# A change to a kernel

A Trainium2 kernel in raw Bass. Each change is traced through the code before it is run; then its result is given, and at the end why.

## The inputs

From the reference program:

~~~python
D_MODEL = 1024
BATCH = 1
SEQ = 512
DEPTH = 1
CHUNK = 64
EPS = 1e-6
GMLP_BLOCK = 128
GMLP_GROUPS = 4
GMLP_GROUP_DIM = 128
GMLP_WIDTH = GMLP_GROUPS * GMLP_GROUP_DIM
HG_HEADS = 8
HG_DK = 128
HG_DV = D_MODEL // HG_HEADS
HG_WIDTH = HG_HEADS * HG_DK
HG_VWIDTH = HG_HEADS * HG_DV
N_BRANCH = 2
D_FF = 4 * D_MODEL
IN_SPLITS = (GMLP_WIDTH, GMLP_WIDTH, HG_WIDTH, HG_WIDTH, HG_VWIDTH, HG_VWIDTH, D_MODEL, D_MODEL)
IN_COLS = sum(IN_SPLITS)
DEPTH_2 = 2
N_MIXERS = 2
CONV_K = 4
M_INNER = 2 * D_MODEL
M_HEADS = 4
M_DV = M_INNER // M_HEADS
M_DK = M_DV // 2
M_CHUNK = 64
R_WIDTH = 3 * D_MODEL // 2
R_BLOCKS = 8
R_BS = R_WIDTH // R_BLOCKS
LRU_C = 8.0
N_A = (DEPTH_2 + 1) // 2
N_B = DEPTH_2 // 2
_drawn_inputs = setup_inputs
def setup_inputs(seed=0):
    out = dict(first_inputs(seed))
    for name, value in second_inputs(seed + 1).items():
        if name != "x":
            out[name + "_2"] = value
    return out
def setup_inputs(seed=0):
    import zlib
    import numpy as np
    out = dict(_drawn_inputs(seed))
    spreads = {}
    factors = {'gmlp_ln_g': 2.756,
     'gmlp_ln_b': 7.13,
     'm_b_i_2': 64.0,
     'm_skip_2': 3.602,
     'r_b_a_2': 49.057,
     'r_b_x_2': 24.757,
     'gmlp_bs': 2.86,
     'hg_norm_g': 3.04,
     'm_norm_w_2': 3.03}
    for name, (base, spread) in spreads.items():
        noise = np.random.default_rng([zlib.crc32(name.encode()), seed]).standard_normal(out[name].shape)
        drawn = base * np.exp(spread * noise) if base else spread * noise
        out[name] = __import__('jax').numpy.asarray(drawn.astype(out[name].dtype))
    for name, factor in factors.items():
        out[name] = (out[name] * factor).astype(out[name].dtype)
    return out
~~~

## The kernel

This version passes the check below. Parts that the changes do not touch are left out, as marked.

~~~python
from contextlib import ExitStack
import concourse.bass as bass
from concourse import mybir
F32 = mybir.dt.float32
F32R = mybir.dt.float32r
U8 = mybir.dt.uint8
ALU = mybir.AluOpType
ACT = mybir.ActivationFunctionType
P = 128
S = 512
NT = S // P
D = 1024
DT = D // P
EPS = 1e-6
RING = 4
PANEL = 8 * P
# ... lines 17 to 20 left out
HH = 8
# ... lines 22 to 25 left out
JK, JQ = JOBS.index("k"), JOBS.index("q")
# ... lines 27 to 36 left out
RG = 4
RT = 3
RW = 1536
R_TAP = (0, RG - 1)
UP_AT = [0, 1, 2, 5, 3, 4, 6, 7]
# ... lines 42 to 50 stand in the diff
H_P, H_T, H_N = 8, 8, 4
U_P, U_T, U_N = 40, 40, 8
O_P, O_T = 72, 72
F_P, F_T, F_N = 80, 80, 16
M_P, M_NP, M_T, M_NT = 144, 20, 144, 32
# ... lines 56 to 59 left out
def plan_mlstm():
# ... lines 61 to 72 left out
    assert (p, t) == (M_P + MH * M_NP, M_T + MH * M_NT)
    return a_p, a_t, b_p, b_t, d_p, d_t
M_AP, M_AB, M_BP, M_BT, M_DP, M_DT = plan_mlstm()
# ... lines 76 to 116 left out
ROWS = {}
# ... lines 118 to 124 left out
        at = 0
# ... lines 126 to 133 left out
class Steps:
    def __init__(self, eng, sem):
        self.eng, self.sem, self.n = eng, sem, 0
# ... lines 137 to 140 left out
    def loop(self, turns, per, body, first=0):
        start = self.n
        with self.eng.Fori(0, turns) as i:
            self.n = start + i * per
            before = [0]
# ... lines 146 to 149 left out
class Counted:
# ... lines 151 to 156 left out
    def taken(self):
        self.steps.link = self.real
        return self.made
def two_blocks(nc, A, out, stop=None):
    ctx = ExitStack()
    with ctx:
        def sem(name):
            return ctx.enter_context(nc.semaphore(name))
        place = [(nc.sbuf_base + ROW // 2 - 1) // ROW * ROW + ROW // 2]
        def sb(name, shape, dt, at=None):
# ... lines 167 to 179 left out
        w_hi = sb("w_hi", [P, RING, PANEL], F32R)
        w_lo = sb("w_lo", [P, RING, PANEL], F32R)
        xT = sb("xT", [P, DT, S], F32)
        h_hi = sb("h_hi", [P, DT, S], F32R)
        h_lo = sb("h_lo", [P, DT, S], F32R)
        ident = sb("ident", [P, P], F32)
        ones = sb("ones", [P, P], F32)
# ... lines 187 to 193 left out
        sq = sb("sq", [P, 2, S], F32)
        rstd = sb("rstd", [P, S], F32)
        hf = sb("hf", [P, 2, S], F32)
# ... lines 197 to 256 left out
        f_hi = sb("f_hi", [P, FORMS, NC, HALF], F32R, a)
        f_lo = sb("f_lo", [P, FORMS, NC, HALF], F32R, a)
        fr = sb("fr", [P, 2, S], F32, a)
        ff = sb("ff", [P, 2, S], F32, a)
# ... lines 261 to 333 left out
        at = SHEET_ROWS[2]
# ... lines 335 to 349 left out
        bank = [ctx.enter_context(nc.psum_tensor(f"bank{b}", [P, S], F32)) for b in range(8)]
# ... lines 351 to 353 left out
        panel_done = [sem(f"panel_done{s}") for s in range(RING)]
        taken = [sem(f"taken{b}") for b in range(RING)]
# ... lines 356 to 371 left out
        sq_made = sem("sq_made")
        sq_used = sem("sq_used")
        ss_done = sem("ss_done")
        rstd_made = sem("rstd_made")
        hi_made = sem("hi_made")
        h_made = sem("h_made")
# ... lines 378 to 408 left out
        f_made = sem("f_made")
        ft_made = sem("ft_made")
        fthi_made = sem("fthi_made")
        s_made = sem("s_made")
        sum_hi = sem("sum_hi")
        sum_lo_dve = sem("sum_lo_dve")
# ... lines 415 to 420 stand in the diff
        ss2_done = sem("ss2_done")
        r1_made = sem("r1_made")
        v_made = sem("v_made")
        r2_made = sem("r2_made")
# ... lines 425 to 487 left out
        def panel_split(eng, p, i=0, per=0):
            eng.wait_ge(lo_ready[p % RING], p // RING + 1 + i * (per // RING))
        def upper_split(eng, p, i=0, per=0):
            eng.wait_ge(hi_ready[p % RING], p // RING + 1 + i * (per // RING))
        def tile_full(eng, p, i=0, per=0):
            eng.wait_ge(panel_done[p % RING], p // RING + 1 + i * (per // RING))
        def tile_taken(eng, t, i=0, per=0):
            eng.wait_ge(taken[t % RING], t // RING + 1 + i * (per // RING))
# ... lines 496 to 500 left out
        def both_gains(j):
            return cols[:, 0, BOTH_AT + j:BOTH_AT + j + 1]
        def col(name, j, n=P):
            sheet, at, _ = ROWS[name]
            return cols[0:n, sheet, at + j:at + j + 1]
        @block.sync
        def _(sp):
# ... lines 508 to 510 left out
            def rows(sheets_, loaded):
                for name, (sheet, at, n) in ROWS.items():
                    if sheet in sheets_:
                        src = A[name]
                        while len(src.shape) > 1:
                            src = src.rearrange("a b -> (a b)") if len(src.shape) == 2 else src.rearrange(
# ... lines 517 to 545 left out
            def ups(i):
# ... lines 547 to 549 left out
                for at in range(U_N):
                    n = next(n for n in range(U_N) if up_at(i, n) == at)
                    src, col0, kt = parts[n % 4]
# ... lines 553 to 639 left out
        def _(pool):
# ... lines 641 to 669 left out
            QP = PANEL // PIECES
            def lower(s, part, full):
                return pool.tensor_tensor(w_lo[:, s, part], full, w_hi[:, s, part].bitcast(F32), ALU.subtract)
            def panel_lower(s, i, at):
                pool.wait_ge(hi_ready[s], i + at)
                for q in range(PIECES):
                    part = slice(q * QP, (q + 1) * QP)
                    ins = lower(s, part, raw[:, s, part])
                ins.then_inc(lo_ready[s], 1)
            def pair_lower(i, c):
# ... lines 680 to 682 left out
                for q in range(PIECES):
                    part = slice(q * QP, (q + 1) * QP)
                    ins = lower(0, part, raw[:, one, part])
# ... lines 686 to 688 left out
                for q in range(PIECES):
                    part = slice(q * QP, (q + 1) * QP)
                    ins = lower(2, part, sums[:, part])
# ... lines 692 to 694 left out
                for q in range(2):
                    part = slice(q * QP, (q + 1) * QP)
                    ins = lower(3, part, raw[:, two, S + q * QP:S + (q + 1) * QP])
# ... lines 698 to 710 left out
        def _(pe):
# ... lines 712 to 740 left out
            def bank_ready(t, i=0, per=0):
                if t >= RING:
                    pe.wait_ge(taken[t % RING], t // RING + i * (per // RING))
            def dense(p, t, i=0, per=0, per_t=None, hi=h_hi, lo=h_lo, kt=8, need=None, width=1, between=None):
                for e in range(width):
                    bank_ready(t + e, i, per if per_t is None else per_t)
                products(p, [bank[(t + e) % RING][:] for e in range(width)], hi, lo, kt, i, per, need, between)
            def normed(n):
                return lambda k: pe.wait_ge(h_made, DT * n + k + 1)
# ... lines 750 to 814 left out
            def head_levels(i):
                def free(b, n):
                    aux_released(pe, b, AUX_H[b] + n, i, H_AUX[b])
# ... lines 818 to 835 left out
                for m in range(2, NMASK):
# ... lines 837 to 840 left out
                    pe.wait_ge(qk_made, i * NJ + JOBS.index(h) + 1)
                    for n in range(NT):
                        c = slice(n * P, n * P + (64 if h == 64 else P))
                        right = qk[:, m - 2, n * P:(n + 1) * P].rearrange("p (b two t) -> p b two t", two=2,
# ... lines 845 to 874 left out
            def head_sum(i):
                aux_released(pe, 7, AUX_H[7] + 2, i, H_AUX[7])
                pe.wait_ge(hsq_made, i + 1)
                pe.matmul(bank[7][:], ones[:], hsq, start=True, stop=True).then_inc(hss_done, 1)
            def up(i, n):
# ... lines 880 to 883 left out
                hi, lo = {1: (ya_hi, ya_lo), 3: (o_hi, o_lo)}.get(n % 4, (h_hi, h_lo))
                at = up_at(i, n)
                dense(U_P + at, U_T + at, i, U_N, hi=hi, lo=lo, kt=4 if n % 4 == 1 else 8)
# ... lines 887 to 911 left out
            with pe.Fori(0, DT // 2 - 1) as i:
                for n in range(U_N):
                    up(i + 1, n)
            for j in range(DT):
                dense(O_P + j, O_T + j, hi=mix_hi, lo=mix_lo,
                      need=(lambda k: pe.wait_ge(mix_made, k + 2)) if j == 0 else None)
# ... lines 918 to 924 stand in the diff
                    if first and e == 0:
                        added_sums(1)
                if first:
                    aux_released(pe, 5, AUX_N1[5])
                    aux_released(pe, 6, AUX_N1[6])
                for c in range(NC):
# ... lines 931 to 961 stand in the diff
                        mm = pe.matmul(dst, w_lo[:, s, at], f_hi[:, form, k, :], start=False, stop=(k == NC - 1),
                                       skip_group_check=True)
                    mm.then_inc(turn_done, 1)
            ffn(0, first=True)
            with pe.Fori(0, 3) as i:
                ffn(i + 1)
            spans = [(0, 0, 4), (512, 1, 5), (896, 2, 6), (1152, 3, 6)]
            def score_bank(n):
                return bank[[4, 5, 6, 6][n]], [0, 0, 0, 256][n]
# ... lines 971 to 977 stand in the diff
                for k in range(DT):
                    pe.matmul(bank[5][0:8, :], wg_hi[:, k, :], h_hi[:, k, :], start=(k == 0), stop=False)
                    pe.matmul(bank[5][0:8, :], wg_hi[:, k, :], h_lo[:, k, :], start=False, stop=False)
                    mm = pe.matmul(bank[5][0:8, :], wg_lo[:, k, :], h_hi[:, k, :], start=False, stop=(k == DT - 1))
# ... lines 982 to 992 left out
            def casts(i):
                aux_released(pe, 7, AUX_M[7] + i * M_AUX[7])
                pe.wait_ge(gates_formed, 4)
                rows = sel[:, i, :]
# ... lines 997 to 1008 stand in the diff
                        gate_rows()
                    if i == 0 and e == 3:
                        forget_rows()
                    if i == 0 and e == 6:
                        turn_b()
            def m_attend(i):
                def free(b, n):
                    aux_released(pe, b, AUX_M[b] + n + i * M_AUX[b])
                p0, t0 = M_BP[i], M_BT[i]
                for z in range(2):
                    dense(p0 + z, t0 + 2 * z, hi=xc_hi, lo=xc_lo, kt=4, width=2,
                          need=(lambda k: pe.wait_ge(xcs_made, i * MT + (k + 1))) if z == 0 else None)
                    if i == 0 and z == 0:
                        casts(0)
                for z in range(2):
                    p = p0 + 2 + z
                    panel_split(pe, p)
                    if z == 0:
                        pe.wait_ge(xm_made, (i + 1) * MT)
                    for n in range(NT):
                        if z == 0:
                            bank_ready(t0 + 4 + n)
                        dst = bank[(t0 + 4 + n) % RING][:]
                        c = slice(n * P, (n + 1) * P)
                        for k in range(2 * z, 2 * z + 2):
                            wh = w_hi[:, p % RING, (k - 2 * z) * S:(k - 2 * z + 1) * S]
                            wl = w_lo[:, p % RING, (k - 2 * z) * S:(k - 2 * z + 1) * S]
# ... lines 1036 to 1041 left out
                    mm.then_inc(panel_done[p % RING], 1)
                    if z == 0:
# ... lines 1044 to 1046 left out
                        free(4, 0)
# ... lines 1048 to 1088 left out
                def mean():
                    free(5, 2)
                    pe.wait_ge(hsum_made, (i + 1) * (MT - 1))
                    pe.matmul(bank[5][:], ones_m[:], rstd[:], start=True, stop=True).then_inc(mean_done, 1)
# ... lines 1093 to 1128 left out
            def m_output(i):
                for e in range(4):
                    dense(M_DP[i] + e, M_DT[i] + 2 * e, hi=my_hi, lo=my_lo, kt=4, width=2,
                          need=(lambda k: pe.wait_ge(ys_made, i * MT + (k + 1))) if e == 0 else None)
# ... lines 1133 to 1190 left out
            def r_output(i, ahead=None):
                for e in range(4):
# ... lines 1193 to 1197 left out
                    else:
                        dense(R_OP[i] + e, R_OT[i] + 2 * e, hi=hi, lo=lo, kt=RT, width=2,
                              need=(lambda k: pe.wait_ge(rys_made, RT * i + k + 1)) if e == 0 else None)
# ... lines 1201 to 1254 left out
        def _(act):
# ... lines 1256 to 1264 left out
            def scale_upper(j, gain):
                act.activation(h_hi[:, j, :], xT[:, j, :], ACT.Identity, scale=gain).then_inc(hi_made, 1)
            def scaled_upper(n, j, gain):
                scale_upper(j, gain)
                square(n, j)
# ... lines 1270 to 1359 left out
            def head_z(i):
# ... lines 1361 to 1363 left out
                act.activation(zo, bank[(H_T + 3) % RING][:], ACT.Silu).then_inc(taken[(H_T + 3) % RING], 1)
# ... lines 1365 to 1367 left out
            def head_kT(i):
# ... lines 1369 to 1372 left out
                act.sem_inc(kT_made, 1)
            def head_square(i):
                act.wait_ge(av_done, i + 1)
                act.activation(hsq, bank[6][:], ACT.Square).then_inc(hsq_made, 1)
            def head_root(i):
                act.wait_ge(hss_done, i + 1)
                act.activation(hrs, bank[7][:], ACT.Ln, bias=eps, scale=1.0 / P).then_inc(aux_free[7], 1)
                act.wait_ge(aux_free[7], AUX_H[7] + 3 + i * H_AUX[7])
                act.activation(hrs, hrs, ACT.Exp, scale=-0.5).then_inc(hrs_made, 1)
# ... lines 1382 to 1387 left out
            act.activation(qq, bank[(H_T + 1) % RING][:].rearrange("p (n t) -> p n t", t=P), ACT.Silu)\
               .then_inc(taken[(H_T + 1) % RING], 1)
# ... lines 1390 to 1412 left out
            last = HH - 1
            head_kT(last)
            head_square(last)
            def ups(i):
                for e in range(2):
                    for z in range(2):
                        n = 4 * e + 2 * z
                        p, q = up_at(i, n), up_at(i, n + 1)
                        first = isinstance(i, int) and n == 0
                        tile_full(act, U_P + p, i, U_N)
                        if not first:
                            upper(U_P + n + 4, i, U_N)
                        act.activation(sg[:, z, :], bank[(U_T + p) % RING][:], ACT.Sigmoid)\
                           .then_inc(taken[(U_T + p) % RING], 1)
                        tile_full(act, U_P + q, i, U_N)
                        upper(U_P + n + 5, i, U_N)
                        if first:
                            head_root(last)
                            head_upper(last)
# ... lines 1432 to 1439 left out
            link(act.activation(ctmp, ctmp, ACT.Exp, scale=-1.0))
            act.activation(ctmp, ctmp, ACT.Ln, bias=1.0).then_inc(c8_made, 1)
            for j in range(DT):
                tile_full(act, O_P + j)
                upper(O_P + j + 4)
                tile_taken(act, O_T + j)
# ... lines 1446 to 1469 stand in the diff
            def ffn(i, first=False, last=False):
                def squared(e):
                    c, z = e // 2, e % 2
                    tile_taken(act, F_T + e, i, F_N)
                    if c:
                        act.wait_ge(f_made, i * (5 * NC) + 5 * c)
                    act.activation(ff[:, z, :], fr[:, z, :], ACT.Square).then_inc(ff_made, 1)
                    if z == 0:
                        act.activation(f_hi[:, 0, c, :], fr[:, 0, 0:HALF], ACT.Square).then_inc(fhi_made, 1)
                        act.wait_ge(ft_made, i * (3 * NC) + (3 * c + 1))
                        act.activation(f_hi[:, 3, c, :], ft[:, 0, :], ACT.Copy).then_inc(fthi_made, 1)
                    else:
                        act.activation(f_hi[:, 1:3, c, :], fr[:, 1, :].rearrange("p (a s) -> p a s", a=2),
                                       ACT.Square).then_inc(fhi_made, 1)
                        act.wait_ge(ft_made, i * (3 * NC) + (3 * c + 2))
                        act.activation(f_hi[:, 4, c, :], ft[:, 1, :], ACT.Copy).then_inc(fthi_made, 1)
                        act.wait_ge(ft_made, i * (3 * NC) + (3 * c + 3))
                        act.activation(f_hi[:, 5:7, c, :], ft[:, 2:4, :], ACT.Copy).then_inc(fthi_made, 1)
                for e in range(4):
                    tile_full(act, F_P + e, i, F_N)
                    upper(F_P + e + 4, i, F_N)
                    if first and e == 0:
                        root_sums(1)
                    squared(e)
                pair_upper(i, 0, lambda panel: squared(4 + panel))
                for c in range(NC):
                    if c + 1 < NC:
# ... lines 1497 to 1513 stand in the diff
            act.wait_ge(gates_loaded, 48)
# ... lines 1515 to 1520 stand in the diff
            def conv_out(i, c):
                act.wait_ge(conv_made, i * MT + (c + 1))
                act.activation(xc[:, c, :], xc[:, c, :], ACT.Silu).then_inc(xc_made, 1)
                act.wait_ge(xc_made, i * MT + (c + 1))
                act.activation(xc_hi[:, c, :], xc[:, c, :], ACT.Copy).then_inc(xchi_made, 1)
            def m_xm(i, c):
                tile_taken(act, M_AB[i] + c)
                act.activation(xm_hi[:, c, :], xm[:, c, PAD:], ACT.Copy).then_inc(xmhi_made, 1)
            def m_o(i, c):
                tile_taken(act, M_AB[i] + 4 + c)
                act.activation(og[:, c, :], og[:, c, :], ACT.Sigmoid).then_inc(o_made, 1)
            def m_casts(i):
                act.wait_ge(m_cast, i + 1)
                act.activation(enm, bank[7][:], ACT.Exp, scale=-1.0).then_inc(aux_free[7], 1)
                act.wait_ge(r_cast, i + 1)
                act.activation(nr, bank[5][:], ACT.Copy).then_inc(aux_free[5], 1)
            def first_root():
                act.wait_ge(ss_done, SUM_TURN[2])
                act.activation(rstd[:], bank[4][:], ACT.Ln, bias=eps, scale=1.0 / D).then_inc(aux_free[4], 1)
                act.wait_ge(aux_free[4], NORM_AUX[2] + 1)
                act.activation(sq[:, 0, :], rstd[:], ACT.Exp, scale=-1.0).then_inc(r1_made, 1)
                act.activation(rstd[:], rstd[:], ACT.Exp, scale=-0.5).then_inc(r1_made, 1)
            def second_root():
                act.wait_ge(v_made, 1)
                link(act.activation(hf[:, 1, :], hf[:, 1, :], ACT.Ln, bias=eps, scale=1.0 / D))
                act.activation(hf[:, 1, :], hf[:, 1, :], ACT.Exp, scale=-0.5).then_inc(r2_made, 1)
# ... lines 1547 to 1549 left out
            def gates_soft():
# ... lines 1551 to 1554 left out
                link(act.activation(gt[:], gt[:], ACT.Exp, scale=-1.0))
                act.activation(gt[:], gt[:], ACT.Ln, bias=1.0).then_inc(gates_act, 1)
            def m_first():
                p = M_AP[0]
# ... lines 1559 to 1611 left out
            def m_attend(i):
                p0, t0 = M_BP[i], M_BT[i]
                for z, dst in ((0, mq), (1, mk)):
                    follow(p0 + z)
                    for e in range(MQ):
                        t = t0 + 2 * z + e
                        act.activation(dst[:, e, :], bank[t % RING][:], ACT.Copy,
                                       scale=1.0 / 16 if z == 0 else 1.0).then_inc(taken[t % RING], 1)
# ... lines 1620 to 1696 left out
            def r_inputs(i):
                for c in range(RT):
# ... lines 1699 to 1701 left out
                    if i in R_TAP:
# ... lines 1703 to 1706 left out
                        act.activation(rc[:, c, :], xr[:, c, 1:1 + S], ACT.Identity, bias=col("r_conv_b_2", f),
                                       scale=r_tap(0, f)).then_inc(tap_made, 1)
# ... lines 1709 to 1783 left out
            def half_root(half):
                act.wait_ge(ss_done, SUM_TURN[4] + half)
                act.activation(r_tok[:, 2 * half:2 * half + 2], bank[2 + half][:, 0:2], ACT.Sqrt, bias=eps,
                               scale=1.0 / D).then_inc(ss_read, 1)
# ... lines 1788 to 1806 left out
        def _(dve):
# ... lines 1808 to 1812 left out
            def scale_lower(n, j, gain):
                dve.wait_ge(hi_made, DT * n + j + 1)
                dve.scalar_tensor_tensor(h_lo[:, j, :], xT[:, j, :], gain, h_hi[:, j, :].bitcast(F32),
                                         ALU.mult, ALU.subtract).then_inc(h_made, 1)
# ... lines 1817 to 1819 left out
            def add_square(n, j):
                dve.wait_ge(sq_made, DT * (n - 1) + j + 1)
                if j == 1:
                    dve.tensor_tensor(rstd[:], sq[:, 0, :], sq[:, 1, :], ALU.add).then_inc(sq_used, 2)
                elif j >= 2:
                    dve.wait_ge(sq_used, DT * (n - 1) + j)
                    dve.tensor_tensor(rstd[:], rstd[:], sq[:, j % 2, :], ALU.add).then_inc(sq_used, 1)
# ... lines 1827 to 1901 left out
            def head_prepare(i):
# ... lines 1903 to 1927 left out
                def weigh(j):
# ... lines 1929 to 1942 left out
                    else:
# ... lines 1944 to 1948 left out
                        k1, _ = halves(kk[:], h)
# ... lines 1950 to 1956 left out
            def head_masks(i):
                turns = 0
# ... lines 1959 to 1978 left out
                for m in range(2, NMASK):
# ... lines 1980 to 1985 left out
                    src = bank[b][0:rows, at:at + 256].rearrange("p (nb t) -> p nb t", t=h)
                    mask = mask4[0:rows, m, :].rearrange("p (nb t) -> p nb t", t=h)
                    turn()
                    ins = dve.copy_predicated(dst, mask, src)
# ... lines 1990 to 2061 left out
            dve.sem_inc(c8_made, 1)
            link(dve.tensor_tensor(cols[:, 0, BOTH_AT:BOTH_AT + DT], cols[:, 0, ROWS["final_norm"][1]:ROWS["final_norm"][1] + DT],
                                   cols[:, 0, ROWS["ln_g_2"][1]:ROWS["ln_g_2"][1] + DT], ALU.mult))
            dve.sem_inc(gains_made, 1)
# ... lines 2066 to 2069 left out
            def weight_sums(i, c):
                n = c % NC
                one, two = raw[:, 2 * n % RING, :], raw[:, (2 * n + 1) % RING, :]
                to = ss[:, n % 2]
                base_s = 4 * c
                p = F_P + 8 + 2 * n
                def first():
                    panel_loaded(dve, p, i, F_N)
                    panel_loaded(dve, p + 1, i, F_N)
                    if c > 1 or not isinstance(i, int) or i > 0:
                        dve.wait_ge(sum_lo_pool, i * (2 * NC) + (2 * c - 2))
                    dve.tensor_tensor(to[:, 1, :], two[:, 0:S], two[:, S:2 * S], ALU.add).then_inc(s_made, 1)
                def second():
                    dve.tensor_tensor(to[:, 2, :], one[:, 0:S], two[:, 0:S], ALU.subtract).then_inc(s_made, 1)
                def third():
                    dve.wait_ge(s_made, i * (4 * NC) + (base_s + 1))
                    dve.tensor_tensor(to[:, 0, :], to[:, 1, :], one[:, 0:S], ALU.subtract).then_inc(s_made, 1)
                def fourth():
                    dve.wait_ge(s_made, i * (4 * NC) + (base_s + 3))
                    dve.tensor_tensor(to[:, 3, :], one[:, S:2 * S], to[:, 0, :], ALU.subtract).then_inc(s_made, 1)
                def lower(half):
                    dve.wait_ge(sum_hi, i * (2 * NC) + (2 * c + 1))
                    part = slice(half * S, (half + 1) * S)
                    dve.tensor_tensor(w_lo[:, 1, part], to[:, half, :], w_hi[:, 1, part].bitcast(F32),
                                      ALU.subtract).then_inc(sum_lo_dve, 1)
                return first, second, third, fourth, lower
            def ffn(i, last=False):
                def halves_of(ap):
                    return ap.rearrange("p (a s) -> p a s", a=2)
                def relu(e):
# ... lines 2100 to 2102 left out
                    dve.scalar_tensor_tensor(fr[:, e % 2, :], bank[(F_T + e) % RING][:], 0.0, rstd[:], ALU.max,
                                             ALU.mult).then_inc(taken[(F_T + e) % RING], 1)
                def forms(e):
                    c, z = e // 2, e % 2
                    dve.wait_ge(ff_made, i * DT + (e + 1))
                    if z == 0:
                        dve.tensor_tensor(ft[:, 0, :], ff[:, 0, HALF:S], ff[:, 0, 0:HALF], ALU.subtract)\
                           .then_inc(ft_made, 1)
                        dve.wait_ge(fhi_made, i * DT + (e + 1))
                        dve.tensor_tensor(f_lo[:, 0, c, :], ff[:, 0, 0:HALF], f_hi[:, 0, c, :].bitcast(F32),
                                          ALU.subtract).then_inc(f_made, 1)
                        dve.wait_ge(fthi_made, i * (3 * NC) + (3 * c + 1))
                        dve.tensor_tensor(f_lo[:, 3, c, :], ft[:, 0, :], f_hi[:, 3, c, :].bitcast(F32),
                                          ALU.subtract).then_inc(f_made, 1)
                    else:
                        dve.wait_ge(ft_made, i * (3 * NC) + (3 * c + 1))
                        dve.tensor_tensor(ft[:, 1, :], ff[:, 1, HALF:S], ft[:, 0, :], ALU.subtract)\
                           .then_inc(ft_made, 1)
                        dve.wait_ge(fhi_made, i * DT + (e + 1))
                        dve.tensor_tensor(f_lo[:, 1:3, c, :], halves_of(ff[:, 1, :]),
                                          f_hi[:, 1:3, c, :].bitcast(F32), ALU.subtract).then_inc(f_made, 1)
                        dve.tensor_tensor(ft[:, 2, :], ff[:, 1, HALF:S], ff[:, 0, HALF:S], ALU.subtract)
                        dve.wait_ge(ft_made, i * (3 * NC) + (3 * c + 2))
                        dve.tensor_tensor(ft[:, 3, :], ff[:, 1, 0:HALF], ft[:, 1, :], ALU.subtract)\
                           .then_inc(ft_made, 1)
                        dve.wait_ge(fthi_made, i * (3 * NC) + (3 * c + 2))
                        dve.tensor_tensor(f_lo[:, 4, c, :], ft[:, 1, :], f_hi[:, 4, c, :].bitcast(F32),
                                          ALU.subtract).then_inc(f_made, 1)
                        dve.wait_ge(fthi_made, i * (3 * NC) + (3 * c + 3))
                        dve.tensor_tensor(f_lo[:, 5:7, c, :], ft[:, 2:4, :], f_hi[:, 5:7, c, :].bitcast(F32),
                                          ALU.subtract).then_inc(f_made, 1)
                first, second, third, fourth, lower = weight_sums(i, 0)
                for e in range(8):
                    relu(e)
                    forms(e)
                    if e == 4:
                        first()
                        second()
                        third()
                        fourth()
# ... lines 2143 to 2208 stand in the diff
            dve.tensor_tensor(wg_lo[:], wg[:], wg_hi[:].bitcast(F32), ALU.subtract).then_inc(gates_formed, 1)
            dve.memset(mst2[:].bitcast(F32), 0.0)
            link(dve.memset(rneg2[:].bitcast(F32), 0.0))
            ffn(3, last=True)
            def first_sums():
                dve.wait_ge(r1_made, 1)
                dve.wait_ge(ss2_done, 1)
                dve.tensor_tensor(hf[:, 1, :], bank[7][:], sq[:, 0, :], ALU.mult).then_inc(aux_free[7], 1)
                dve.wait_ge(aux_free[7], AUX_N2[7] + 1)
                dve.sem_inc(v_made, 1)
            def both_roots():
                dve.wait_ge(r1_made, 2)
                dve.wait_ge(r2_made, 1)
                dve.tensor_tensor(r12[:], rstd[:], hf[:, 1, :], ALU.mult).then_inc(rstd_made, 1)
                dve.wait_ge(rstd_made, 3)
            def gate_rows():
# ... lines 2225 to 2227 left out
                dve.sem_inc(gates_formed, 1)
            def gates_b():
                dve.wait_ge(gates_act, 2)
                link(dve.scalar_tensor_tensor(gf[:], gf[:], 0.0, gt[:], ALU.min, ALU.subtract))
                link(dve.tensor_tensor_scan(gF[:], gone[:], gf[:], 0.0, ALU.mult, ALU.add))
                dve.tensor_tensor(gb[:], gi[:], gF[:], ALU.subtract).then_inc(gates_formed, 1)
                dve.wait_ge(gates_formed, 3)
            def gates_m():
                link(dve.tensor_tensor_scan(gr[:], gb[:], gb[:], 0.0, ALU.max, ALU.max))
                dve.tensor_tensor(gF[:], gr[:], gF[:], ALU.add)
# ... lines 2238 to 2243 left out
                dve.sem_inc(gates_formed, 1)
# ... lines 2245 to 2250 left out
                    dve.scalar_tensor_tensor(xT[:, j, :], xT[:, j, :], col("final_norm", j), rstd[:], ALU.mult,
                                             ALU.mult)
# ... lines 2253 to 2260 left out
            def m_xm(i, c):
                tile_full(dve, M_AP[i] + c)
                dve.tensor_tensor(xm[:, c, PAD:], bank[(M_AB[i] + c) % RING][:], r12[:], ALU.mult)\
                   .then_inc(taken[(M_AB[i] + c) % RING], 1)
            def m_conv(i, c):
# ... lines 2266 to 2273 left out
                dve.scalar_tensor_tensor(xc[:, c, :], xm[:, c, 4:4 + S], tap(3),
                                         xc[:, c, :], ALU.mult, ALU.add).then_inc(conv_made, 1)
# ... lines 2276 to 2278 left out
            def m_o(i, c):
                tile_full(dve, M_AP[i] + 4 + c)
                dve.tensor_tensor(og[:, c, :], bank[(M_AB[i] + 4 + c) % RING][:], r12[:], ALU.mult)\
                   .then_inc(taken[(M_AB[i] + 4 + c) % RING], 1)
            def m_first():
                dve.wait_ge(sq2_used, DT)
# ... lines 2285 to 2665 left out
~~~

## The check

Each version is built for the chip and then run in the instruction-level simulator with its race detector on. The run must end, and the outputs must be finite and agree with the reference within bounds. A version can fail by a data race, a semaphore race, a deadlock, NaN or inf, wrong values, a read of memory that it has not written, or a refusal by the build. The simulator fills memory that was never written with NaN and refuses most reads of bytes that still belong to an earlier tile. The race detector takes semaphore waits and drains, with what follows from them, as order. Queue order serves between TensorE's matmuls and transposes, except in the row-tile case below; on another engine it does not order a compute instruction's write after an earlier compute instruction's read, whatever the distance. It also counts as data races, when nothing orders them, two engines on one PSUM bank and 32-partition quadrant, reads included; two matmuls from different row tiles of one tiling mode into one bank and quadrant; and two Pool instructions in which different Q7 cores both read or both write the same 16 partitions, the cores being counted from each operand's start partition. A wait on an engine's compute instruction covers its earlier compute instructions. Most reads of SBUF or PSUM bytes last written under another tensor's name are refused, padding included.

## Change 1, to the kernel above

~~~diff
--- before.py
+++ after.py
@@ -42,9 +42,20 @@
 HALF = S // 2
 FORMS = 7
 NC = 4
-TURNS = [(0, 0, 0), (0, 1, 1), (1, 0, 4), (1, 1, 3), (2, 0, 5), (2, 1, 2), (3, 0, 6)]
-REGION = [0, 2, 0, 1, 0, 1, 0]
+TURNS = {"p1": (0, 0, 0), "p2": (0, 1, 1), "p6": (1, 0, 4), "p5": (1, 1, 3), "p7": (2, 0, 5), "p3": (2, 1, 2),
+         "p4": (3, 0, 6)}
+REGION = {"p1": 0, "p2": 2, "p6": 0, "p5": 1, "p7": 0, "p3": 1, "p4": 0}
+FIRST_PAIR = ["p1", "p5", "p2", "p6", "p3", "p7", "p4"]
+NEXT_PAIR = ["p1", "p2", "p6", "p5", "p7", "p3", "p4"]
 CHAIN = 5
+def turns(c):
+    return NEXT_PAIR if c else FIRST_PAIR
+def turn_at(c, name):
+    return turns(c).index(name) + 1
+def region(c, name):
+    return 2 if c == 0 and name == "p4" else REGION[name]
+def panel_turns(c):
+    return [max(turn_at(c, n) for n in turns(c) if TURNS[n][0] == s) for s in range(4)]
 def ff_tile(n):
     return n % 2 * NC + n // 2
 G_P, G_T = 0, 0
@@ -415,6 +426,7 @@
         sum_lo_pool = sem("sum_lo_pool")
         turn_done = sem("turn_done")
         chain = sem("chain")
+        drained = sem("drained")
         gains_made = sem("gains_made")
         sq2_made = sem("sq2_made")
         sq2_used = sem("sq2_used")
@@ -918,7 +930,8 @@
             def added_sums(n):
                 aux_released(pe, 4, NORM_AUX[n])
                 pe.wait_ge(sq_used, DT * n)
-                pe.matmul(bank[4][:], ones[:], rstd[:], start=True, stop=True).then_inc(ss_done, 1)
+                pe.matmul(bank[4][:], ones[:], hf[:, 0, :] if n == 2 else rstd[:], start=True,
+                          stop=True).then_inc(ss_done, 1)
             def ffn(i, first=False):
                 for e in range(8):
                     dense(F_P + e, F_T + e, i, F_N, need=normed(1) if first and e == 0 else None)
@@ -931,31 +944,39 @@
                     pair(i, c)
             def pair(i, c):
                 p, t = F_P + 8 + 2 * c, F_T + 8 + c // 2 * RING + c % 2
-                for n, (s, half, form) in enumerate(TURNS):
-                    dst = bank[[c % 2, 2 + c % 2, 5 + c % 2][REGION[n]]][:, 0:HALF]
-                    if n == 0:
+                def read(n):
+                    pe.wait_ge(chain, i * (CHAIN * NC) + (CHAIN * c + n))
+                def formed(n, k):
+                    if c == 0:
+                        pe.wait_ge(f_made, i * (5 * NC) + (5 * k + n))
+                for name in turns(c):
+                    s, half, form = TURNS[name]
+                    r = region(c, name)
+                    dst = bank[[c % 2, 2 + c % 2, 5 + c % 2][r]][:, 0:HALF]
+                    if name == "p1":
                         bank_ready(t, i, F_N)
                         panel_split(pe, p, i, F_N)
-                    elif n == 2:
+                    elif name == "p6":
                         pe.wait_ge(sum_lo_dve, i * (2 * NC) + (2 * c + 1))
-                        pe.wait_ge(chain, i * (CHAIN * NC) + (CHAIN * c + 1))
-                    elif n == 3:
+                        read(1)
+                    elif name == "p5":
                         bank_ready(t + 2, i, F_N)
                         pe.wait_ge(sum_lo_dve, i * (2 * NC) + (2 * c + 2))
-                    elif n == 4:
+                    elif name == "p7":
                         pe.wait_ge(sum_lo_pool, i * (2 * NC) + (2 * c + 1))
-                        pe.wait_ge(chain, i * (CHAIN * NC) + (CHAIN * c + 3))
-                    elif n == 5:
+                        read(3 if c else 4)
+                    elif name == "p3":
                         pe.wait_ge(sum_lo_pool, i * (2 * NC) + (2 * c + 2))
-                        pe.wait_ge(chain, i * (CHAIN * NC) + (CHAIN * c + 4))
-                    elif n == 6:
+                        read(4 if c else 2)
+                    elif name == "p4":
                         panel_split(pe, p + 1, i, F_N)
-                        pe.wait_ge(chain, i * (CHAIN * NC) + (CHAIN * c + 5))
+                        read(5 if c else 3)
                     for k in range(NC):
-                        if c == 0 and n in (0, 1, 2, 4):
-                            pe.wait_ge(f_made, i * (5 * NC) + (5 * k + {0: 1, 1: 3, 2: 4, 4: 5}[n]))
+                        if name in ("p1", "p5", "p2", "p6", "p7"):
+                            formed({"p1": 1, "p5": 2, "p2": 3, "p6": 4, "p7": 5}[name], k)
                         at = slice(half * S + k * P, half * S + (k + 1) * P)
-                        pe.matmul(dst, w_hi[:, s, at], f_hi[:, form, k, :], start=(k == 0 and n in (0, 1, 3)),
+                        pe.matmul(dst, w_hi[:, s, at], f_hi[:, form, k, :],
+                                  start=(k == 0 and (name in ("p1", "p2", "p5") or r == 2)),
                                   stop=False, skip_group_check=True)
                         pe.matmul(dst, w_hi[:, s, at], f_lo[:, form, k, :], start=False, stop=False,
                                   skip_group_check=True)
@@ -971,7 +992,7 @@
             def second_sums():
                 aux_released(pe, 7, AUX_N2[7])
                 pe.wait_ge(sq2_used, DT)
-                pe.matmul(bank[7][:], ones[:], hf[:, 0, :], start=True, stop=True).then_inc(ss2_done, 1)
+                pe.matmul(bank[7][:], ones[:], hf[:, 1, :], start=True, stop=True).then_inc(ss2_done, 1)
             def gate_rows():
                 aux_released(pe, 5, AUX_MP[5])
                 pe.wait_ge(gates_formed, 1)
@@ -997,12 +1018,29 @@
                 pe.matmul(bank[7][:], rows, mst2[:], start=True, stop=True).then_inc(m_cast, 1)
                 aux_released(pe, 5, AUX_M[5] + i * M_AUX[5])
                 pe.matmul(bank[5][:], rows, rneg2[:], start=True, stop=True).then_inc(r_cast, 1)
+            def first_panel(p, t):
+                bank_ready(t)
+                dst, s = bank[t % RING][:], p % RING
+                upper_split(pe, p)
+                for k in range(DT):
+                    pe.wait_ge(hi_made, DT * 2 + k + 1)
+                    pe.matmul(dst, w_hi[:, s, k * P:(k + 1) * P], h_hi[:, k, :], start=(k == 0), stop=False)
+                panel_split(pe, p)
+                for k in range(DT):
+                    pe.matmul(dst, w_lo[:, s, k * P:(k + 1) * P], h_hi[:, k, :], start=False, stop=False)
+                for k in range(DT):
+                    pe.wait_ge(h_made, DT * 2 + k + 1)
+                    mm = pe.matmul(dst, w_hi[:, s, k * P:(k + 1) * P], h_lo[:, k, :], start=False, stop=(k == DT - 1))
+                mm.then_inc(panel_done[s], 1)
             def m_inputs(i):
                 for e in range(8):
-                    dense(M_AP[i] + e, M_AB[i] + e, need=normed(2) if i == 0 and e == 0 else None)
+                    if i == 0 and e == 0:
+                        first_panel(M_AP[0], M_AB[0])
+                    else:
+                        dense(M_AP[i] + e, M_AB[i] + e)
                     if i and e == 3:
                         casts(i)
-                    if i == 0 and e == 0:
+                    if i == 0 and e == 1:
                         added_sums(2)
                         second_sums()
                     if i == 0 and e == 2:
@@ -1446,24 +1484,24 @@
                 scaled_upper(1, j, col("norm_ffn", j))
             def pair_upper(i, c, before=None):
                 p = F_P + 8 + 2 * c
-                def free(turns, panel):
+                def free(panel):
                     if c:
-                        act.wait_ge(turn_done, i * (FORMS * NC) + (FORMS * (c - 1) + turns))
+                        act.wait_ge(turn_done, i * (FORMS * NC) + (FORMS * (c - 1) + panel_turns(c - 1)[panel]))
                     else:
                         tile_full(act, F_P + 4 + panel, i, F_N)
                         if before:
                             before(panel)
                 sums = ss[:, c % 2].rearrange("p a c -> p (a c)")
-                free(2, 0)
+                free(0)
                 panel_loaded(act, p, i, F_N)
                 act.activation(w_hi[:, 0, :], raw[:, p % RING, :], ACT.Copy).then_inc(hi_ready[p % RING], 1)
-                free(4, 1)
+                free(1)
                 act.wait_ge(s_made, i * (4 * NC) + (4 * c + 3))
                 act.activation(w_hi[:, 1, :], sums[:, 0:2 * S], ACT.Copy).then_inc(sum_hi, 1)
-                free(6, 2)
+                free(2)
                 act.wait_ge(s_made, i * (4 * NC) + (4 * c + 4))
                 act.activation(w_hi[:, 2, :], sums[:, 2 * S:4 * S], ACT.Copy).then_inc(sum_hi, 1)
-                free(7, 3)
+                free(3)
                 panel_loaded(act, p + 1, i, F_N)
                 act.activation(w_hi[:, 3, 0:S], raw[:, (p + 1) % RING, S:2 * S], ACT.Copy)\
                    .then_inc(hi_ready[(p + 1) % RING], 1)
@@ -1497,17 +1535,22 @@
                         pair_upper(i, c + 1)
                     else:
                         for panel in range(RING):
-                            act.wait_ge(turn_done, i * (FORMS * NC) + (FORMS * c + [2, 4, 6, 7][panel]))
+                            act.wait_ge(turn_done, i * (FORMS * NC) + (FORMS * c + panel_turns(c)[panel]))
                             act.sem_inc(panel_done[panel], 2)
                             upper(F_P + F_N + panel, i, F_N)
                     if last:
                         for e, at in ((2 * c, 2), (2 * c + 1, 0)):
                             tile_taken(act, F_T + 8 + c // 2 * RING + at + c % 2, i, F_N)
-                            scaled_upper(2, e, both_gains(e))
-                            if e >= 2:
-                                act.wait_ge(sq2_used, e - 1)
-                            act.activation(ff[:, e % 2, :], xT[:, e, :], ACT.Square,
-                                           scale=col("final_norm", e)).then_inc(sq2_made, 1)
+                            scale_upper(e, both_gains(e))
+                        for e in [(0, 1), (2, 3), (4,), (5, 6, 7)][c]:
+                            both_squares(e)
+            def both_squares(e):
+                to = ff if e % 2 else sq
+                if e >= 2:
+                    act.wait_ge(sq2_used, e - 1)
+                act.activation(to[:, 0, :], xT[:, e, :], ACT.Square).then_inc(sq2_made, 1)
+                act.activation(to[:, 1, :], xT[:, e, :], ACT.Square,
+                               scale=col("final_norm", e)).then_inc(sq2_made, 1)
             ffn(0, first=True)
             act.wait_ge(gains_made, 1)
             steps.loop(2, 0, ffn, 1)
@@ -1515,6 +1558,7 @@
             act.activation(wg_hi[:].rearrange("p k c -> p (k c)"), wg[:].rearrange("p k c -> p (k c)"),
                            ACT.Copy).then_inc(gates_act, 1)
             ffn(3, last=True)
+            act.sem_inc(sq_made, DT)
             def follow(p):
                 tile_full(act, p)
                 upper(p + RING)
@@ -2143,66 +2187,77 @@
                     if e == 6:
                         lower(0)
                         lower(1)
-                def spread(e):
-                    scale_lower(2, e, both_gains(e))
-                    yield
-                    add_square(2, e)
-                    yield
-                    dve.wait_ge(sq2_made, e + 1)
+                def add_squares(e):
+                    dve.wait_ge(sq2_made, 2 * (e + 1))
                     if e == 1:
-                        dve.tensor_tensor(hf[:, 0, :], ff[:, 0, :], ff[:, 1, :], ALU.add).then_inc(sq2_used, 2)
+                        dve.tensor_tensor(hf[:], sq[:], ff[:], ALU.add).then_inc(sq2_used, 2)
                     elif e >= 2:
                         dve.wait_ge(sq2_used, e)
-                        dve.tensor_tensor(hf[:, 0, :], hf[:, 0, :], ff[:, e % 2, :], ALU.add).then_inc(sq2_used, 1)
-                    yield
-                def tiles(c):
-                    for e in (2 * c, 2 * c + 1):
-                        yield from spread(e)
+                        dve.tensor_tensor(hf[:], hf[:], (ff if e % 2 else sq)[:], ALU.add).then_inc(sq2_used, 1)
                 for c in range(NC):
                     r1, r2, r3 = bank[c % 2], bank[2 + c % 2], bank[5 + c % 2]
                     x1, x2 = xT[:, 2 * c, :], xT[:, 2 * c + 1, :]
-                    at = FORMS * c
-                    behind = tiles(c - 1) if last and c else iter(())
-                    def add(n, x, src, op, sem_):
-                        dve.wait_ge(turn_done, i * (FORMS * NC) + (at + n))
-                        dve.tensor_tensor(x, x, src[:, 0:HALF], op).then_inc(sem_, 1)
-                    def added(n):
-                        dve.wait_ge(chain, i * (CHAIN * NC) + (CHAIN * c + n))
-                    if c + 1 < NC:
-                        first, second, third, fourth, lower = weight_sums(i, c + 1)
-                    more = c + 1 < NC
-                    add(1, x1[:, 0:HALF], r1, ALU.add, chain)
-                    if more:
-                        first()
-                    next(behind, None)
-                    added(1)
-                    add(2, x1[:, 0:HALF], r3, ALU.add, chain)
-                    if more:
-                        second()
-                    next(behind, None)
-                    add(3, x1[:, HALF:S], r1, ALU.add, chain)
-                    if more:
-                        third()
-                    next(behind, None)
-                    add(4, x2[:, HALF:S], r2, ALU.add, chain)
-                    if more:
-                        fourth()
-                    next(behind, None)
-                    added(4)
-                    add(5, x2[:, HALF:S], r1, ALU.add, chain)
-                    if more:
-                        lower(0)
-                    next(behind, None)
-                    added(3)
-                    add(6, x1[:, HALF:S], r2, ALU.add, taken[2 + c % 2])
-                    if more:
-                        lower(1)
-                    next(behind, None)
-                    add(7, x2[:, 0:HALF], r1, ALU.add, taken[c % 2])
-                    added(5)
+                    left, right = slice(0, HALF), slice(HALF, S)
+                    work = list(weight_sums(i, c + 1)) if c + 1 < NC else []
+                    lower = work.pop() if work else None
+                    reads = [0]
+                    def add(name, x, src, op, frees=None, before=0):
+                        if before:
+                            dve.wait_ge(chain, i * (CHAIN * NC) + (CHAIN * c + before))
+                        dve.wait_ge(turn_done, i * (FORMS * NC) + (FORMS * c + turn_at(c, name)))
+                        ins = dve.tensor_tensor(x, x, src[:, left], op)
+                        if frees is None:
+                            reads[0] += 1
+                            ins.then_inc(chain, 1)
+                        else:
+                            ins.then_inc(frees, 1)
+                    def behind(n):
+                        if n < 4 and work:
+                            work[n]()
+                        elif lower and n < 6:
+                            lower(n - 4)
+                        elif last and c == NC - 1:
+                            scale_lower(2, n, both_gains(n))
+                        elif last and c and n == 6:
+                            add_squares(c)
+                    if c == 0:
+                        add("p1", x1[:, left], r1, ALU.add)
+                        behind(0)
+                        add("p5", x2[:, right], r2, ALU.add)
+                        behind(1)
+                        add("p2", x1[:, left], r3, ALU.add, before=1)
+                        behind(2)
+                        add("p6", x1[:, right], r1, ALU.add)
+                        behind(3)
+                        add("p3", x1[:, right], r2, ALU.add, taken[2 + c % 2], before=4)
+                        behind(4)
+                        add("p7", x2[:, left], r1, ALU.add, drained)
+                        add("p7", x2[:, right], r1, ALU.add, before=2)
+                        behind(5)
+                        dve.wait_ge(drained, i + 1)
+                        add("p4", x2[:, left], r3, ALU.add, taken[c % 2], before=5)
+                        behind(6)
+                    else:
+                        add("p1", x1[:, left], r1, ALU.add)
+                        behind(0)
+                        add("p2", x1[:, left], r3, ALU.add, before=1)
+                        behind(1)
+                        add("p6", x1[:, right], r1, ALU.add)
+                        behind(2)
+                        add("p5", x2[:, right], r2, ALU.add)
+                        behind(3)
+                        add("p7", x2[:, right], r1, ALU.add, before=4)
+                        behind(4)
+                        add("p3", x1[:, right], r2, ALU.add, taken[2 + c % 2], before=3)
+                        behind(5)
+                        add("p4", x2[:, left], r1, ALU.add, taken[c % 2], before=5)
+                        behind(6)
+                    assert reads[0] == CHAIN
                 if last:
-                    for _ in tiles(NC - 1):
-                        pass
+                    scale_lower(2, DT - 1, both_gains(DT - 1))
+                    for e in range(3, DT):
+                        add_squares(e)
+                    dve.sem_inc(sq_used, DT)
             ffn(0)
             steps.loop(2, 0, ffn, 1)
             dve.wait_ge(gates_act, 1)
~~~

### Trace

1. The hunks, in the order of the diff.
 - Tables: `TURNS` and `REGION` become dicts. `FIRST_PAIR` orders the turns for c=0 and `NEXT_PAIR` for the rest; helpers `turn_at`, `region` and `panel_turns` are added.
 - New semaphore `drained`.
 - PE `added_sums`: for n=2 it reads `hf[:, 0, :]` in place of `rstd`, into bank 4.
 - PE `pair`: new turn order, chain thresholds, `f_made` waits and start flags; banks c%2, 2+c%2, 5+c%2.
 - PE `second_sums`: reads `hf[:, 1, :]`, into bank 7.
 - PE `first_panel`/`m_inputs`: the first panel waits on `hi_made`, then `lo_ready`, then `h_made`; the sums move to e==1.
 - ACT `pair_upper`: thresholds come from `panel_turns`.
 - ACT tail: `scale_upper` plus `both_squares` into `sq` and `ff`; `act.sem_inc(sq_made, DT)`.
 - DVE tail: `add_squares` into `hf`, a new order of adds, and `dve.sem_inc(sq_used, DT)`.

2. Turn numbers. For c=0, p1=1, p5=2, p2=3, p6=4, p3=5, p7=6, p4=7. `panel_turns(0)` is [3,4,6,7]: panel 0 is p1/p2, panel 1 is p5/p6, panel 2 is p3/p7, panel 3 is p4. For c>0 it is [2,4,6,7], the old literals. ACT overwrites `w_hi[:, 0]` for c=1 only after turn 3, which is the last read by p2. This closes.

3. Chain for c=0. DVE increments: p1 1, p5 2, p2 3, p6 4, second p7 read 5. p3 goes to `taken[2]`, the first p7 read to `drained`, p4 to `taken[0]`. `reads[0]` is 5, equal to `CHAIN`.
 - p6 rewrites bank 0 after `read(1)`, the p1 read. p3 rewrites bank 2 after `read(2)`, the p5 read. p7 rewrites bank 0 after `read(4)`, the p6 read. p4 rewrites bank 5 after `read(3)`, the p2 read.
 - For c>0 the order is p1 1, p2 2, p6 3, p5 4, p7 5, with PE reads 1, 3, 4, 5, as before.
 No PE write meets a DVE read in one bank.

4. Is bank 5 free for c=2, now that p4 of c=0 sits there? For c=2, t=80+8+4+0=92, so `bank_ready` waits `taken[0]` >= 23. Tile 88 makes that count, and its increment rides on the p4 read of bank 5. The same wait covers the two p7 reads of bank 0, because the p4 add waits on `drained` and on chain 5. Closed.

5. Sums and accumulation. For c=0, x2 left gets r1 = p1+p6+p7 and then r3 = p4; formerly it got one sum of the four. x1 right gets p1+p6, then p5+p3; x2 right gets p5, then p1+p6+p7. The values agree. p4 starts afresh through `r == 2`, and its bank's p2 value has already been read. p6, p7 and p3 have no start, so by the Trainium skill's PSUM page they accumulate where p1 or p5 set the bits. p1 and p5 start in different banks, so neither clears the other.

6. In-place adds on DVE: x1 left waits chain 1; x1 right waits 4 (c=0) or 3; x2 right waits 2 or 4; x2 left for c=0 waits `drained` at i+1. `drained` gains one per ffn, reaching 4 at i=3. Each threshold names the preceding write.

7. `f_made` for c=0: form 0 is 1, form 3 is 2, forms 1:3 are 3, form 4 is 4, forms 5:7 are 5. `formed` gives p1 1, p5 2, p2 3, p6 4, p7 5. p3 (form 2) follows p2 and p4 (form 6) follows p7 in TensorE program order. For k=3, p5 waits for 17, which is forms(6) on DVE; `sum_lo_dve` comes just after, at e==6. Neither depends on PE turns. Closed.

8. Could `behind` stall? `work` keeps four functions after `pop`, so n=0..3 are the sums and n=4,5 the lowers. In c=0, `lower(0)` follows the p3 add and waits `sum_hi` 3 (i=0), which needs turns 3 and 4 and the third sum from `behind(2)`. Turn 4 needs only chain 1, already given. No cycle.

9. Last ffn, squares. ACT does e=0,1 at c=0, 2,3 at c=1, 4 at c=2, 5..7 at c=3. DVE does `add_squares(1)` at the end of c=1, `add_squares(2)` at the end of c=2, and 3..7 at the tail. After add e, `sq2_used` is e+1. ACT e waits e-1, so e=2 and 3 wait for add 1, e=4 for add 2 and e=5 for add 3. Add 3 follows `scale_lower(2, 7)`, whose `hi_made` 24 comes from `scale_upper(7)`, issued before `both_squares(5)`. `sq2_made` at add e must be 2(e+1); add 1 needs 4, given at c=0. Nothing waits in a circle, and `sq`/`ff` are not rewritten before being read. The final `sq2_used` is 8.

10. `first_panel`: w_hi times h_hi waits `hi_ready` and `hi_made` 17..24; w_lo waits `lo_ready`; h_lo waits `h_made` 17..24. `scale_upper` and `scale_lower` run j=0..7 in order, so the counts match the tiles. `panel_done` rises on the final matmul. Moving the sums behind e==1 needs panel M_AP[0]+1, whose uppers `upper(F_P + F_N + panel)` are issued in the ffn tail. Closed as far as printed; ACT's `m_first` is left out.

11. Who orders `hf[:, 0, :]` before PE reads it? The last writer is `add_squares(7)`: `dve.tensor_tensor(hf[:], hf[:], (ff if e % 2 else sq)[:], ALU.add).then_inc(sq2_used, 1)`. It raises `sq2_used` to 8 on completion. The reader, `added_sums(2)`, waits `pe.wait_ge(sq_used, DT * n)`, which is 16. Norm 1 left `sq_used` at 8, and the other 8 come from the bare `dve.sem_inc(sq_used, DT)` after the loop. Between the last add and that increment DVE waits on nothing. `add_squares(7)` itself waits only for `sq2_used` 7, which is add 6.

12. Does the bare increment stand for completion? The Trainium skill's PSUM page says that semaphore operations run on the sequencer, which waits for earlier instructions to be dispatched and not to complete; for a standalone barrier it puts the increment on a drain. The kernel's own lines wait first: `dve.wait_ge(aux_free[7], AUX_N2[7] + 1)` stands before `dve.sem_inc(v_made, 1)`. The new tail has no such wait, so the increment can be seen with add 7 still writing.

13. Does another path order the read? PE's `h_made` 24 comes from `scale_lower(2, 7)`, issued before adds 3..7. The ring waits of panel e==1 concern weights and tiles. `second_sums` does wait `sq2_used` >= 8, but it is issued after `added_sums(2)`. The bank 4 wait concerns an earlier use of that bank. No printed wait covers add 7.

14. Remaining places. `hf[:, 1, :]` in `second_sums` is covered by `sq2_used`, and `first_sums` overwrites it after `ss2_done`. The `sq_made` increment is bookkeeping with no data behind it. `first_root` writes `sq[:, 0, :]` after `ss_done`, which inherits the same weak order against add 6, but add 6 is covered because DVE waited for it before add 7 and the increment.

15. The turn reordering and the bank handoffs hold. The fault that stands is PE's read of `hf[:, 0, :]` against DVE's last add, signalled by an increment that does not wait for it. The forecast is a data race on `hf`. The remaining doubt is whether the detector lets a sequencer increment cover the engine instruction before it.

Verdict before the run: it fails with a data race (chance of passing: 25 in 100).

### Result

The version failed with a data race.

~~~text
RaceCondition: Single-core race (core 0)
READ(hf_64) without proper synchronization with prior op WRITE(hf_64) which is DVE instruction #899, but this READ is only synchronized with DVE instructions through #898.
Prior Instruction I-11969 : DVE TensorTensor wait:S[sq2_used]>=7 out=[dt.float32@hf_64_set:[[1024, 128], [1, 1024]]] in=[dt.float32@hf_64_set:[[1024, 128], [1, 1024]], dt.float32@ff_108_set:[[1024, 128], [1, 1024]]] op=AluOpType.add  update:S[sq2_used]++1
Current Instruction I-4247 :  PE Matmult wait:S[sq_used]>=16 out=[dt.float32@bank4_set:[[512, 128], [1, 512]]] in=[dt.float32@hf_64_set:[[1024, 128], [1, 512]], dt.float32@ones_56_set:[[128, 128], [1, 128]]] start_tensor_calc=True stop_tensor_calc=True tile_size=(128, 128) tile_position=(0, 0)  update:S[ss_done]++1
~~~

## Trying a fix

Steps 11 to 13 found it: DVE instruction #899, waiting `sq2_used` >= 7, is `add_squares(7)`. The PE Matmult waiting `sq_used` >= 16 is `added_sums(2)`, covered only through #898. The bare increment needs add 7's completion first; `sq2_used` at 8 supplies it.

~~~diff
--- before.py
+++ after.py
@@ -2258,4 +2258,5 @@
                     for e in range(3, DT):
                         add_squares(e)
+                    dve.wait_ge(sq2_used, DT)
                     dve.sem_inc(sq_used, DT)
             ffn(0)
~~~

DVE now waits until add 7 has raised `sq2_used` to 8, by 2 at add 1 and by 1 at each of adds 2 to 7, so `sq_used` 16 implies a finished `hf`. The wait names only DVE's own earlier increments, so it adds no circle and changes no count. The remaining risk is a second fault in left-out code that reuses `sq`, `hf` or the norm counters. Chance of passing: 84 in 100.

The patched version passed the check.

The pass confirms that the race on `hf` is gone and that no second fault shows in the check; the patched version was not run on a chip. The patch cures the fault. It gives up only the overlap of add 7 with DVE's increment. The printed code shows another place to mend: PE's wait in `added_sums` for n=2 could name `sq2_used`.

## Why change 1 failed

The rule that decides is on the Trainium skill's PSUM page: a semaphore operation on the sequencer waits for earlier instructions to be dispatched, not completed. Before the change, `added_sums` read `rstd`, and `sq_used` took its counts from increments attached to the adds in `add_square`. A chip is exposed too: PE could sum a partly updated `hf[:, 0, :]`. Neither version was run on a chip, so wrong values there were not observed.

The trace in hindsight. Steps 11 to 13 decided it, and the message confirms their finding. Step 8 is false in "Turn 4 needs only chain 1": p6 also waits `sum_lo_dve` and `f_made`, and turns 1 to 3 precede it on PE; those waits are met earlier, so its no-cycle finding stands. Step 11 is false in "waits only for `sq2_used` 7": `dve.wait_ge(sq2_made, 2 * (e + 1))` also makes `add_squares(7)` wait for 16, but that wait is for ACT's squares and does not cover add 7's own write, so the finding stands. The result settles step 15's doubt: a bare increment does not cover the engine instruction before it. The pass of the patched version agrees with the findings of steps 2 to 10, as far as the check goes. Step 10 rested partly on the left-out ACT `m_first`.

To carry over. When a change replaces increments attached to producing instructions by one bare `sem_inc`, check that its engine first waits for the last producer's completion or drains, or that the reader waits on a count attached to that producer.
